# A change to a kernel

A Trainium2 kernel in Tile. Each change is traced through the code before it is run; then its result is given, and at the end why.

## The inputs

From the reference program:

~~~python
D_MODEL = 1024
BATCH = 1
SEQ = 2048
DEPTH = 1
HEAD_DIM = 64
N_ATTN_HEADS = 12
ATTN_WIDTH = N_ATTN_HEADS * HEAD_DIM
N_FOURIER_GROUPS = 4
FOURIER_GROUP_DIM = 64
FOURIER_WIDTH = N_FOURIER_GROUPS * FOURIER_GROUP_DIM
MIX_WIDTH = ATTN_WIDTH + FOURIER_WIDTH
IN_PROJ_WIDTH = 3 * ATTN_WIDTH + FOURIER_WIDTH
DILATED_PATTERNS = ((128, 1), (512, 4), (2048, 16))
N_REL_BUCKETS = 32
REL_MAX_DISTANCE = 1024
D_FF = 2816
CONV_WIDTH = 3
EPS = 1e-6
NEG_INF = -1e30
kernel_name = "hymba_dilated_fnet_convglu_block"
_first_inputs = setup_inputs
_narrow_inputs = setup_inputs
~~~

The reference program's inputs, by name, type and shape:

~~~text
x: float32 [1, 2048, 1024]
norm_mix_gain: float32 [1, 1024]
w_in: float32 [1, 1024, 2560]
attn_out_gain: float32 [1, 768]
rel_bias_table: float32 [32, 12]
fourier_w: float32 [1, 4, 64, 64]
fourier_b: float32 [1, 4, 64]
fourier_out_gain: float32 [1, 256]
w_out: float32 [1, 1024, 1024]
norm_ffn_gain: float32 [1, 1024]
w_gate: float32 [1, 1024, 2816]
w_val: float32 [1, 1024, 2816]
conv_w: float32 [1, 3, 2816]
conv_b: float32 [1, 2816]
w_down: float32 [1, 2816, 1024]
final_norm_gain: float32 [1024]
~~~

## The kernel

This version passes the check below. Parts that the changes do not touch are left out, as marked.

~~~python
import math
from contextlib import ExitStack
import numpy as np
import concourse.bass as bass
import concourse.tile as tile
import concourse.bass_isa as bass_isa
from concourse import mybir
F32 = mybir.dt.float32
F16 = mybir.dt.float16
BF16 = mybir.dt.bfloat16
I32 = mybir.dt.int32
AF = mybir.ActivationFunctionType
OP = mybir.AluOpType
AX = mybir.AxisListType.X
PSUM = bass.MemoryType.PSUM
DRAM = bass.MemoryType.DRAM
S = 2048
D = 1024
# ... lines 19 to 21 left out
KT = D // 128
# ... lines 23 to 31 left out
RW = HD + 2
# ... lines 33 to 78 left out
class Staged:
    def __init__(self, block, key, col, tag, queue):
        self.b, self.tag = block, tag
        self.st = block.wst.tile([128, KT, 256], F32, name="wst_v")
        n = IN_W if key == "w_in" else D
# ... lines 84 to 116 left out
class Block:
# ... lines 118 to 197 left out
    def run(self):
        tc, nc, io = self.tc, self.nc, self.io
        with ExitStack() as ctx:
# ... lines 201 to 204 left out
            self.x2_d = self.dram.tile([S, D], F32, name="x2_d")
            self.wst = ec(self.pool("wst", 2))
            with ExitStack() as mid:
# ... lines 208 to 214 left out
                self.gc = ctx.enter_context(self.pool("ga", 1))
# ... lines 216 to 225 left out
    def pool(self, name, bufs, space=None, **kw):
# ... lines 227 to 229 left out
    def gains(self, first):
# ... lines 231 to 243 left out
        yield
# ... lines 245 to 254 left out
        yield
# ... lines 256 to 266 left out
        yield
# ... lines 268 to 278 left out
    def mixer(self):
# ... lines 280 to 283 left out
        with ExitStack() as ctx:
# ... lines 285 to 289 left out
            pv = tc.alloc_tile_pool(name="pv", bufs=1, side="right", reuse_waits="tile")
# ... lines 291 to 311 left out
    def bias_load(self, xr):
        self.hot, tab = [], xr.tile([32, NH], F32, name="tab")
        self.dma(tab, self.io["rel_bias_table"])
        for j in range(3):
            t = xr.tile([128, D], F32, name="x", bufs=4)
# ... lines 317 to 330 left out
    def project(self, pv):
        nc, io, sm = self.nc, self.io, self.small
        xr = self.tc.alloc_tile_pool(name="xr", bufs=1, side="right", reuse_waits="tile")
        uT = self.uT = [self.fu.tile([128, 2, S], F16, name=f"uT{j}") for j in range(2)]
        rows, stat, W = {}, {}, {}
        def load(c, js=range(4), queue=nc.sync):
            for j in js:
                rows.setdefault(c, []).append(xr.tile([128, D], F32, name="x", bufs=4))
                queue.dma_start(rows[c][j], sub(io["x"], (4 * c + j) * 128 * D, [[D, 128], [1, D]]))
        def squares(c, js):
            if js[0] == 0:
                stat[c] = sm.tile([128, 4], F32, name="xss")
            for j in js:
                sq = xr.tile([128, D], BF16, name="sq")
                nc.scalar.activation(sq, rows[c][j], AF.Square, accum_out=stat[c][:, j:j + 1])
        def norm(c, js):
            r = self.rstd(stat[c][:, js[0]:js[-1] + 1], D, "xr", width=4)
# ... lines 348 to 354 left out
        def fourier_in(c, j):
            o, sl, js = self.mmtile(), slice(c * 512, (c + 1) * 512), slice(j * 128, (j + 1) * 128)
            w = W["f"]
# ... lines 358 to 366 left out
        next(gains)
# ... lines 368 to 372 left out
        next(gains)
# ... lines 374 to 376 left out
        next(gains)
# ... lines 378 to 397 left out
        def first_f():
            self.finv = self.const.tile([128, 1], F32, name="finv")
            nc.vector.tensor_copy(self.finv, wf.inv)
            wf.split(halves(W["f"]))
        def bound_f():
            W["f"] = xr.tile([128, 2, KT, 256], F16, name="wf")
            wf.bound(W["f"][:, 0]).root()
        def next_load():
            W["1"] = self.staged("w_in", 2 * AW + 256, "w1")
        def next_split():
            W["1"] = W["1"].split(halves(pv.tile([128, 2, KT, 256], F16, name="w_v")))
        gains = self.gains(False)
        at(0, "V", 0, bound_f, *(lambda k=k: half_turn(k, 1) for k in range(KT)))
        at(0, "V", 1, lambda: next(gains), lambda: self.qk_load(0), lambda: load(1), wf.scale, first_f)
        at(0, "V", 2, self.qk_bound)
        at(0, "V", 3, lambda: self.qk_scale(0), lambda: self.qk_split(0, False), lambda: self.qk_split(1), lambda: next(gains))
# ... lines 414 to 420 left out
        at(0, "U", 1, lambda: next(gains), lambda: self.channel_load(xr))
        at(1, "V", 1, lambda: self.channel_map(xr))
        at(2, "V", 1, lambda: self.fourier_tables(range(2)))
        for n, steps in ((0, ((1, "V", 0), (1, "V", 2), (1, "V", 3), (1, "Q", 2), (1, "Q", 8), (2, "V", 0), (2, "V", 2),
# ... lines 425 to 427 left out
            for a in steps:
                at(*a, lambda out=out: next(out))
        self.wo_steps = out
        at(2, "V", 3, next_load)
        at(2, "Q", 4, lambda: W["1"].top().unit())
        at(2, "Q", 8, lambda: W["1"].scale())
# ... lines 434 to 439 left out
        for c in range(4):
# ... lines 441 to 455 left out
            for q in range(16):
                next(qk)()
# ... lines 458 to 463 left out
        return W["1"]
# ... lines 465 to 534 left out
    def qk_units(self, p):
# ... lines 536 to 561 left out
        for c in range(S // 512):
            for i in range(2):
                for k in range(KT):
                    yield lambda c=c, i=i, k=k: part(c, i, k)
# ... lines 566 to 592 left out
        at = lambda n, fn: self.timers.setdefault(40 * p + n, []).append(fn)
# ... lines 594 to 631 left out
    def attention(self, hT):
# ... lines 633 to 635 left out
        for p in range(self.pairs):
# ... lines 637 to 639 left out
            for b in self.order(p):
                for R, groups, fin in self.batches(p, b):
                    for tiles, h, t0, done in groups:
                        for fn in self.timers.pop(self.G, []):
                            fn()
                        us = [u for u in (next(fill, None) for _ in range(self.share(p, count))) if u]
# ... lines 646 to 648 left out
                        if p + 2 == self.pairs and count == 40:
                            assert next(fill, None) is None
# ... lines 651 to 656 left out
                            next(self.fourier)
# ... lines 658 to 670 left out
    def batches(self, p, b):
        at = self.at
        if b == 0:
            for q4 in range(4):
                R = at.tile([128, 4, 2, RW], F32, name="R0", bufs=7)
# ... lines 676 to 681 left out
                yield R, groups, None
        elif b == 1:
            for rho in range(4):
                R = at.tile([128, 4, 2, RW], F32, name="R", bufs=4)
# ... lines 686 to 689 left out
                yield R, groups, lambda R=R, rho=rho: self.rows_dma(R, self.acc_d[1], p * S * 2 * RW, 2 * RW, 4, rho,
                                                                    0, slice(0, 3), 3, out=True)
        else:
            for g in range(4):
                R = at.tile([128, 4, 2, RW], F32, name="R", bufs=4)
                tiles = [(16, 4 * g + j, None) for j in range(4)]
                yield R, [(tiles, h, 0, h == 1) for h in range(2)], lambda R=R, g=g: self.dma(
# ... lines 697 to 759 left out
    def group(self, p, h, b, tiles, R, t0):
        nc, at, ps = self.nc, self.at, self.ps
# ... lines 762 to 813 left out
        def sums():
# ... lines 815 to 836 left out
        return scores, expo, turn, rest, sums, rows
# ... lines 838 to 849 left out
        nc, at, sm = self.nc, self.at, self.small
# ... lines 851 to 876 left out
    def channel_map(self, xr):
        nc, io, sm = self.nc, self.io, self.small
        ch, wb = self.ch, self.wb
        cwf = xr.tile([128, D], BF16, name="sq").bitcast(F32).rearrange("p (a b n) -> p a b n", a=2, b=2)
# ... lines 881 to 899 left out
    def fourier(self, uT, pv, w1):
# ... lines 901 to 911 left out
        G = fp.tile([128, 16, 256], F32, name="G")
        X = [G[:, r] for r in range(9)]
        Y = [None] + [G[:, 8 + r] for r in range(1, 8)]
        A, B, M = OP.add, OP.subtract, OP.mult
# ... lines 916 to 935 left out
        def gather(i):
            g, r = gs.pop(i), R[i]
            if i == 0:
                stt(X[0], fb, self.kap[:, 1:2], g[:, :256], op0=M, op1=A)
            elif i == 1:
                nc.scalar.activation(X[8], g[:, :256], AF.Copy)
                tt(X[0], X[0], X[8], op=A)
                stt(X[8], X[8], -2.0, X[0], op0=M, op1=A)
# ... lines 944 to 946 left out
            else:
                m = gs.pop("m")
                tt(X[r], g[:, :256], m[:, :256], op=A)
                tt(Y[r], g[:, 256:], m[:, 256:], op=B)
                r = 8 - r
                if r in (1, 2, 3):
                    tt(X[r], X[r], X[8 - r], op=A)
                    stt(X[8 - r], X[8 - r], -2.0, X[r], op0=M, op1=A)
                    tt(Y[r], Y[r], Y[8 - r], op=B)
                    stt(Y[8 - r], Y[8 - r], 2.0, Y[r], op0=M, op1=A)
# ... lines 957 to 967 left out
        for i in range(-1, 16):
# ... lines 969 to 984 left out
            for n, fn in ((1, lambda: next(wo)), (3, w2_load), (5, lambda: next(wo)), (7, lambda: w2[0].top().unit()),
                          (9, lambda: next(wo)), (11, lambda: w2[0].scale()), (13, w2_split)):
                if i == n:
                    fn()
        dft = self.dft16(fp, X, Y)
        norm = {}
        def more():
            if next(dft, None):
# ... lines 993 to 1003 left out
        for n in range(len(vs)):
# ... lines 1005 to 1012 left out
            if n == 14:
# ... lines 1014 to 1017 left out
                yield "rows"
            if n == 18:
                yield "loaded"
        for fn in todo:
            fn()
    def dft16(self, fp, X, Y):
# ... lines 1024 to 1027 left out
        A, B, M = OP.add, OP.subtract, OP.mult
# ... lines 1029 to 1044 left out
        E, M1, M2, M3 = X[:5], Y[1], Y[2], Y[3]
# ... lines 1046 to 1050 left out
        yield
# ... lines 1052 to 1060 left out
        yield
        ends(2, C2, S2)
        ends(6, b, M2)
        O0, O1, O2, O3 = X[8], X[7], X[6], X[5]
        P1, P2, P3, Y4 = Y[7], Y[6], Y[5], Y[4]
# ... lines 1066 to 1073 left out
        yield
# ... lines 1075 to 1085 left out
        yield
# ... lines 1087 to 1119 left out
    def out_weights(self, pool, n):
        nc, sm = self.nc, self.small
        if n == 0:
            self.p_d = self.dram.tile([S, D], F32, name="p_d")
            self.wo_d = self.dram.tile([128, 2, KT, D], F16, name="wo_d")
# ... lines 1125 to 1127 left out
        yield
        for i in range(2):
            st[i].top(am[:, i:i + 1])
            if i == 0:
                yield
        nc.vector.tensor_tensor(am[:, 0:1], am[:, 0:1], am[:, 1:2], op=OP.max)
        m = self.all_max(am[:, 0:1], "wo")
        yield
# ... lines 1136 to 1140 left out
        yield
        for i in range(4):
# ... lines 1143 to 1146 left out
            yield
    def fourier_out(self):
# ... lines 1149 to 1155 left out
        def load(t):
            out[t] = self.wst.tile([128, KT, 256], F32, name="wst_v").rearrange("p (j k) n -> p j (k n)", j=2)
            self.dma(out[t], sub(io["x"], t * 128 * D, [[D, 128], [128 * D, 2], [1, D]]))
        def part(t, n):
# ... lines 1160 to 1168 left out
            if n == 1 and t % 2 == 1:
                src = out.pop(t0)
                self.after(1, lambda: self.dma(sub(self.p_d, t0 * 128 * D, [[D, 128], [128 * D, 2], [1, D]]), src))
        load(0)
        yield
        for t in range(16):
            for n in range(2):
                yield lambda t=t, n=n: part(t, n)
            if t == 3:
                self.wo = self.wp.tile([128, 2, 6, D], F16, name="wo")
# ... lines 1179 to 1216 left out
    def out_proj(self):
# ... lines 1218 to 1220 left out
        with ExitStack() as ctx:
# ... lines 1222 to 1225 left out
            gain = op.tile([128, D], F32, name="gain")
            self.dma(gain, sub(io["norm_ffn_gain"], 0, [[0, 128], [1, D]]))
            def load(n):
                x = op.tile([128, D], F32, name="x2", bufs=3)
                self.tok_dma(x, n, self.p_d, D, queue=nc.scalar)
# ... lines 1231 to 1239 left out
            def h_square(n, ss):
                self.tok_dma(xs[n], n, self.x2_d, D, out=True, queue=nc.scalar)
                st[n] = op.tile([128, 2, D], F16, name="hst", bufs=2)
                nc.scalar.activation(st[n][:, 0].bitcast(BF16), xs[n], AF.Square, scale=D ** -0.5, accum_out=ss)
            def h_norm(n, r):
                hs[n] = h = op.tile([128, D], F32, name="h2", bufs=2)
# ... lines 1246 to 1255 left out
            load(0)
            load(1)
            for n in range(N + 1):
                if n + 3 < N:
                    self.m_load(n + 3)
                if n < N:
                    products(n, 0)
                    products(n, 1)
                if n in (4, 7, 9, 10, 11, 12):
                    self.W0 = next(w0)
                if n:
                    add(n - 1, 1)
                ss = sm.tile([128, 2], F32, name="mss")
                cols = slice(0 if n + 2 < N else 1, 2 if n else 1)
                if n + 2 < N:
                    self.m_square(n + 2, ss[:, 0:1])
                if n:
                    h_square(n - 1, ss[:, 1:2])
                r = self.rstd(ss[:, cols], 1, "xr", width=2)
                tt(r, r, self.ginv[:, 4 + cols.start:4 + cols.stop], op=OP.mult)
                if n:
                    h_norm(n - 1, r[:, cols.stop - cols.start - 1:cols.stop - cols.start])
                if n + 2 < N:
                    self.m_parts(n + 2, r[:, 0:1])
                if n < N:
                    add(n, 0)
                if n:
                    parts(st[n - 1], hs[n - 1])
                if n + 2 < N:
                    self.m_turn(n + 2)
                if n:
                    h_turn(n - 1)
                if n + 2 < N:
                    load(n + 2)
        self.wp.release()
    def glu(self):
        tc, nc, io = self.tc, self.nc, self.io
        H = S // 2
        self.a_d = self.dram.tile([NF, 128, S], F32, name="a_d")
        self.a_max = self.gc.tile([128, 3, NF], F32, name="a_max")
        nc.vector.memset(self.a_max[:, 2], 0.0)
        self.wmax = self.gc.tile([128, NF], F32, name="wmax")
        self.winv = self.gc.tile([128, NK], F32, name="winv")
        self.wscl = self.gc.tile([128, NK], F32, name="wscl")
        h = self.h2T
        with ExitStack() as ctx:
            ec = ctx.enter_context
            T = ec(self.pool("T", 1, side="right")).tile([128, 3, 2, 4, H], F16, name="T")
            gp = self.gp = ec(self.pool("gp", 1))
            ps = self.psC = ec(self.pool("psC", 1, PSUM))
            B = {"11": h[:, :, 0:4, :H], "12": h[:, :, 0:4, H:], "21": h[:, :, 4:8, :H], "22": h[:, :, 4:8, H:]}
            B.update(T1=T[:, 0], T2=T[:, 1], T3=T[:, 2], T4=B["12"])
            self.A1 = gp.tile([128, 7, 2, 4, 128], F16, name="A1")
            W = {0: self.W0, 1: [*self.glu_weights(1, True)][-1]}
            def prod(n, a, b, first=True, last=True, again=False, halves=None):
                for cs in ((0,), (1,)) if halves else ((0, 1),):
                    n = halves[cs[0]] if halves else n
                    for k in range(4):
                        for (x, y) in ((0, 0), (0, 1), (1, 0)):
                            for c in cs:
                                sl = slice(c * 512, (c + 1) * 512)
                                nc.tensor.matmul(bank[n][:, sl], A[:, a, x, k], B[b][:, y, k, sl],
                                                 start=first and k == 0 and (x, y) == (0, 0),
                                                 stop=last and k == 3 and x == 1, skip_group_check=again)
            go, ga = [ec(self.pool(n, 1)) for n in ("go", "gact")]
            sums = self.h_sums(ga, B)
            add, sub_ = OP.add, OP.subtract
            tt_ = nc.vector.tensor_tensor
            weights = lambda j: [*self.glu_weights(j, j < 2)][-1]
            past = None
            for j in range(NF):
                gt, val = [go.tile([128, S], F32, name=n) for n in ("gt", "val")]
                bank = {n: ps.tile([128, H], F32, name=n) for n in "XYZW"}
                A, inv = W.pop(j)
                if j < 2:
                    for b1, b2, col in (("11", "21", "XZ"), ("12", "22", "YW")):
                        for n, a, b in ((col[0], 0, 1), (col[1], 3, 2)):
                            prod(n, a, b1, last=False)
                            prod(n, b, b2, first=False)
                    if past:
# ... lines 1336 to 1344 stand in the diff
                u1, u2 = gt[:, H:], val[:, H:]
                prod("X", 0, "11")
                p1 = ga.tile([128, H], F32, name="p1")
                nc.scalar.activation(p1, bank["X"], AF.Copy)
                past()
                if j == 2:
                    self.down_scale(gp, 1)
                if end:
                    self.down_scale(gp, j)
                prod("Y", 4, "T2")
# ... lines 1355 to 1360 stand in the diff
                else:
                    W[j + 1] = weights(j + 1)
                prod("Z", 3, "T1")
                tt_(u1, bank["Z"], u1, op=add)
                if end:
                    self.gate(j, t, gt, cw, 0, H - 1)
                else:
                    self.down_scale(gp, j)
                prod("W", 6, "22")
                tt_(u1, bank["W"], u1, op=add)
                if not end:
                    past = self.glu_act(ga, j, gt, val, inv)
                    prod("Y", 5, "T3", first=False, again=True)
                    tt_(u2, bank["Y"], p1, op=add)
                    prod("W", 2, "T4")
                    tt_(val[:, :H], u2, bank["W"], op=sub_)
                    tt_(u2, bank["Z"], u2, op=add)
                    continue
                self.gate(j, t, gt, cw, H - 1, S)
                nc.scalar.activation(t[:, H:], t[:, H:], AF.Copy, scale=inv[:, 1:2])
                prod("Y", 5, "T3", first=False, again=True)
                tt_(u2, bank["Y"], p1, op=add)
                tt_(p1, bank["Z"], u2, op=add)
                nc.gpsimd.tensor_tensor(p1, p1, t[:, H:], op=OP.mult)
                bank["V"] = ps.tile([128, H], F32, name="X")
                prod("W", 2, "T4", halves="WV")
                for c in range(2):
                    sl = slice(c * 512, (c + 1) * 512)
                    tt_(val[:, sl], u2[:, sl], bank["WV"[c]][:, sl], op=sub_)
                    self.value(j, c, t, val, inv, sl, sl)
                self.at0 = [self.half() for i in range(2)]
                for i in range(2):
                    self.dma(self.at0[i], self.a_d[NK * i][:, :512])
                self.value(j, 2, None, p1, inv, slice(0, H), slice(H, S))
    def h_sums(self, ga, B):
        nc = self.nc
        H = S // 2
        v, g = nc.vector.tensor_tensor, nc.gpsimd.tensor_tensor
# ... lines 1399 to 1405 stand in the diff
            return t
        def out(dst, t, eng):
            nc.scalar.activation(dst[0], t, AF.Copy)
            eng(dst[1], t, dst[0], op=S_)
        def two():
# ... lines 1411 to 1416 stand in the diff
            v(t2, t2, b[k]["22"][1], op=A_)
            out(b[k]["T2"], t2, v)
            out(b[k]["T1"], t1, g)
        yield
        for n, x, y, eng in (("T3", "22", "12", v), ("T4", "T2", "21", g)):
# ... lines 1422 to 1428 stand in the diff
        for i, key, k0, n in ((0, "w_gate", 0, 8), (2, "w_val", 4, 4), (3, "w_val", 0, 4)):
            nc.sync.dma_start(f[:, i:i + n // 4].rearrange("p s (k n) -> p (s k) n", n=128),
                              sub(io[key], k0 * 128 * DFF + j * 128, [[DFF, 128], [128 * DFF, n], [1, 128]]))
        yield
        am = sm.tile([128, 2], F32, name="am_g")
        for i in range(2):
            nc.vector.tensor_reduce(am[:, i:i + 1], f[:, 2 * i:2 * i + 2].rearrange("p s n -> p (s n)"), axis=AX,
                                    op=OP.max, apply_absolute_value=True)
            yield
        am = self.all_max(am, "wg", 2)
        yield
        s, inv = self.pow2(am, 12, "wg", 2, reduced=True)
        nc.vector.tensor_scalar(inv, inv, self.ginv[:, 3:4], None, op0=OP.mult)
        for i in range(2):
            nc.vector.tensor_scalar(f[:, 2 * i:2 * i + 2], f[:, 2 * i:2 * i + 2], s[:, i:i + 1], None, op0=OP.mult)
        yield
        A = (self.A1 if j % 2 else self.A0)
        if plain:
            self.parts(A[:, :4], f)
        else:
            g = self.wst.tile([128, KT, 256], F32, name="wst_v").rearrange("p (s k) n -> p s (k n)", s=4)
            tt = nc.vector.tensor_tensor
            tt(g[:, 0], f[:, 3], f[:, 2], op=OP.add)
            tt(g[:, 1], g[:, 0], f[:, 0], op=OP.subtract)
            tt(g[:, 2], f[:, 0], f[:, 3], op=OP.subtract)
            tt(g[:, 3], f[:, 1], g[:, 1], op=OP.subtract)
            self.parts(A[:, :3], f[:, :3])
            self.parts(A[:, 3:], g)
        yield A, inv
    def parts(self, dst, src):
        hi, lo = [dst[:, :, x].rearrange("p s k n -> p s (k n)") for x in range(2)]
        self.nc.scalar.activation(hi, src, AF.Copy)
        self.nc.gpsimd.tensor_tensor(lo, src, hi, op=OP.subtract)
    def half(self):
        return self.gc.tile([128, 512], F32, name="half", bufs=3)
    def conv_w(self, j, inv):
        cw = self.small.tile([128, 3], F32, name="cw3")
        self.nc.vector.tensor_scalar(cw, self.vec[:, R_CW + j:R_CB:NF], inv[:, 0:1], None, op0=OP.mult)
        return cw
    def gate(self, j, t, gt, cw, a, b):
        nc = self.nc
        stt = nc.vector.scalar_tensor_tensor
        nc.scalar.activation(t[:, a:b], gt[:, a:b], AF.Identity, scale=cw[:, 1:2],
                             bias=self.vec[:, R_CB + j:R_CB + j + 1])
        a1, b1 = max(a, 1), min(b, S - 1)
        stt(t[:, a1:b], gt[:, a1 - 1:b - 1], cw[:, 0:1], t[:, a1:b], op0=OP.mult, op1=OP.add)
        stt(t[:, a:b1], gt[:, a + 1:b1 + 1], cw[:, 2:3], t[:, a:b1], op0=OP.mult, op1=OP.add)
        nc.scalar.activation(t[:, a:b], t[:, a:b], AF.Silu)
    def value(self, j, x, t, v, inv, sl, tok):
        nc = self.nc
        if t is not None:
            nc.vector.scalar_tensor_tensor(v[:, sl], v[:, sl], inv[:, 1:2], t[:, tok], op0=OP.mult, op1=OP.mult)
        nc.vector.tensor_reduce(self.a_max[:, x, j:j + 1], v[:, sl], axis=AX, op=OP.max, apply_absolute_value=True)
        self.dma(self.a_d[j][:, tok], v[:, sl])
    def glu_act(self, go, j, gt, val, inv):
        t = go.tile([128, S], F32, name="act", bufs=2)
        self.gate(j, t, gt, self.conv_w(j, inv), 0, S)
        def rest():
            for x in (1, 0):
                hs = slice(x * S // 2, (x + 1) * S // 2)
                self.value(j, x, t, val, inv, hs, hs)
        return rest
    def down_scale(self, gp, j):
        nc = self.nc
        st = gp.tile([128, D], F32, name="dws")
        nc.sync.dma_start(st, sub(self.io["w_down"], j * 128 * D, [[D, 128], [1, D]]))
        nc.vector.tensor_reduce(self.wmax[:, j:j + 1], st, axis=AX, op=OP.max, apply_absolute_value=True)
        if j == NF - 1:
            m = self.small.tile([128, NK], F32, name="am_d")
            nc.vector.tensor_tensor(m, self.wmax[:, :NK], self.wmax[:, NK:], op=OP.max)
            s, inv = self.pow2(m, 12, "wd", NK)
            nc.vector.tensor_copy(self.winv, inv)
            nc.vector.tensor_copy(self.wscl, s)
    def down_load(self, k):
        f = self.wst.tile([128, KT, 256], F32, name="wst_v").rearrange("p (s k) n -> p s (k n)", s=4)
        self.dma(f.rearrange("p (i s) n -> p i (s n)", i=2),
                 sub(self.io["w_down"], k * 128 * D, [[D, 128], [NK * 128 * D, 2], [1, D]]))
        return f
    def down_parts(self, k, f, o, b12):
        for d, src in ((o[:, 0], f[:, 0]), (b12, f[:, 1]), (o[:, 1:3], f[:, 2:])):
# ... lines 1509 to 1540 left out
    def down(self):
        tc, nc, io, sm = self.tc, self.nc, self.io, self.small
        with ExitStack() as ctx:
# ... lines 1544 to 1583 left out
            def x_tile(t):
                x = dp.tile([128, D], F32, name="xd", bufs=2)
                self.dma(x, sub(self.x2_d, t * 128 * D, [[D, 128], [1, D]]))
# ... lines 1587 to 1592 left out
            def scale(ss, xs):
                r = self.rstd(ss, D, "xr")
                for i, x in enumerate(xs):
                    stt(x, x, r[:, i:i + 1], fg, op0=OP.mult, op1=OP.mult)
            def store(ts, xs):
                for t, x in zip(ts, xs):
                    self.dma(sub(io["out"], t * 128 * D, [[D, 128], [1, D]]), x)
# ... lines 1600 to 1622 left out
            for k in range(NK):
                for i in range(2):
# ... lines 1625 to 1638 left out
                    if i == 0 and k + 1 < NK:
                        b12[k + 1] = other().bitcast(F16).rearrange("p (x n) -> p x n", x=2)
                        w[k + 1] = dp.tile([128, 7, 2, 512], F16, name=f"wd{k + 1}")
                        g = dp.tile([128, 4, 512], F32, name="sums")
                        self.down_sums(fs[k + 1], g)
                        self.down_parts(k + 1, fs.pop(k + 1), w[k + 1], b12[k + 1])
                    elif i == 0:
# ... lines 1646 to 1648 left out
                        fg = dp.tile([128, 4, 512], F32, name="sums").rearrange("p s n -> p (s n)")[:, :D]
                        self.dma(fg, sub(io["final_norm_gain"], 0, [[0, 128], [1, D]]))
# ... lines 1651 to 1698 left out
            def combine(p, d):
                p1, p6, p7, p5, p3, p2, p4 = p
                onto = lambda d, q, v, s=unit: stt(d, q, s, v, op0=OP.mult, op1=OP.add)
                u, v, z, y = d
                nc.scalar.activation(u, p1, AF.Copy, scale=unit)
# ... lines 1704 to 1711 left out
            def last(t, x, p):
                lo, hi = slice(0, 512), slice(512, 1024)
                x2, x1 = x
                p1, p6, p7, p5, p3, p2, p4 = p
# ... lines 1716 to 1719 left out
                nc.scalar.activation(u, p1, AF.Copy, scale=unit)
# ... lines 1721 to 1739 left out
                r = self.rstd(sv, D, "xr")
# ... lines 1741 to 1743 left out
                for sl, q in ((hi, nc.sync), (lo, nc.scalar)):
                    for i, xi in enumerate((x2, x1)):
                        q.dma_start(sub(io["out"], (t + i) * 128 * D + sl.start, [[D, 128], [1, 512]]), xi[:, sl])
# ... lines 1747 to 1772 left out
def kernel(**inputs):
# ... lines 1774 to 1782 left out
    io["out"] = nc.dram_tensor("out", (1, S, D), F32, kind="ExternalOutput").ap()
# ... lines 1784 to 1786 left out
~~~

## The check

Each version is built for the chip and then run in the instruction-level simulator with its race detector on. The run must end, and the outputs must be finite and agree with the reference within bounds. A version can fail by a data race, a semaphore race, a deadlock, NaN or inf, wrong values, a read of memory that it has not written, or a refusal by the build. The simulator fills memory that was never written with NaN and refuses most reads of bytes that still belong to an earlier tile. Tile gives a tile its slot at its first write; tiles of one tag take their slots in the order in which the code first writes them, while other ready work may be reordered; a deadlock over slots is found when the kernel is built. The race detector takes semaphore waits and drains, with what follows from them, as order. Queue order serves between TensorE's matmuls and transposes, except in the row-tile case below; on another engine it does not order a compute instruction's write after an earlier compute instruction's read, whatever the distance. It also counts as data races, when nothing orders them, two engines on one PSUM bank and 32-partition quadrant, reads included; two matmuls from different row tiles of one tiling mode into one bank and quadrant; and two Pool instructions in which different Q7 cores both read or both write the same 16 partitions, the cores being counted from each operand's start partition. A wait on an engine's compute instruction covers its earlier compute instructions. Most reads of SBUF or PSUM bytes last written under another tensor's name are refused, padding included.

## Change 1, to the kernel above

~~~diff
--- before.py
+++ after.py
@@ -1336,9 +1336,12 @@
                         past()
                         W[2] = weights(2)
                         self.down_scale(gp, 0)
-                    next(sums)
-                    for n, d in (("X", gt[:, :H]), ("Z", val[:, :H]), ("Y", gt[:, H:]), ("W", val[:, H:])):
+                    for i, n, d in ((0, "X", gt[:, :H]), (0, "Z", val[:, :H]), (1, "Y", gt[:, H:]), (0, "W", val[:, H:])):
+                        if i:
+                            next(sums)
                         nc.scalar.activation(d, bank[n], AF.Copy)
+                    if j == 0:
+                        next(sums)
                     past = self.glu_act(ga, j, gt, val, inv)
                     continue
                 end = j == NF - 1
@@ -1355,6 +1358,8 @@
                 tt_(u1, bank["Y"], p1, op=add)
                 prod("X", 1, "21", first=False, again=True)
                 nc.scalar.activation(gt[:, :H], bank["X"], AF.Copy)
+                if j == 2:
+                    next(sums)
                 if end:
                     self.down_first()
                     t, cw = ga.tile([128, S], F32, name="act", bufs=2), self.conv_w(j, inv)
@@ -1399,7 +1404,7 @@
         A_, S_ = OP.add, OP.subtract
         b = [{n: [B[n][:, y, k] for y in range(2)] for n in B} for k in range(4)]
         def diff(t, x, y):
-            d = ga.tile([128, H], F32, name="p1")
+            d = self.gp.tile([128, D], F32, name="dws")
             v(t, x[0], y[0], op=S_)
             g(d, x[1], y[1], op=S_)
             v(t, t, d, op=A_)
@@ -1411,6 +1416,8 @@
             t = ga.tile([128, S], F32, name="act", bufs=2)
             return t[:, :H], t[:, H:]
         for k in range(4):
+            if k == 3:
+                yield
             t1, t2 = two()
             diff(t1, b[k]["12"], b[k]["11"])
             v(t2, b[k]["22"][0], t1, op=S_)
@@ -1422,7 +1429,7 @@
             for k in range(0, 4, 2):
                 for i, t in enumerate(two()):
                     out(b[k + i][n], diff(t, b[k + i][x], b[k + i][y]), eng)
-        yield
+            yield
     def glu_weights(self, j, plain):
         nc, io, sm = self.nc, self.io, self.small
         f = self.wst.tile([128, KT, 256], F32, name="wst_v").rearrange("p (s k) n -> p s (k n)", s=4)
~~~

### Trace

1. The hunks in order.
   - First hunk: the evacuation loop of the `j < 2` branch becomes a loop over `(i, n, d)`. `next(sums)` moves from before the loop to just before bank Y is copied, and an extra `next(sums)` follows the loop when `j == 0`.
   - Second: in the `j >= 2` path, `next(sums)` when `j == 2`, after the copy of bank X to `gt[:, :H]`.
   - Third: the temporary `d` of `diff` leaves pool `ga`, tag `p1`, for pool `gp`, tag `dws`, shape `[128, D]`.
   - Fourth: `if k == 3: yield` at the top of the T1/T2 loop.
   - Fifth: the last `yield` is indented into the T3/T4 loop.

2. Does the number of `next` calls match the yields? The generator yields before k=3 (1), after the k loop (2, the context line `yield`), after T3 (3) and after T4 (4). Calls: j=0 makes one inside the loop, at `i` = 1, and one after it. j=1 makes one inside, and the `j == 0` test fails. j=2 makes one. That is four, and j=3 to 21 make none. No StopIteration arises and no part is left unrun.

3. What is emitted where:
   - j=0, before the copy of Y: T1 and T2 for k=0,1,2.
   - j=0, after the copy of W: T1 and T2 for k=3.
   - j=1, before the copy of Y: all k of T3.
   - j=2: all k of T4.

4. Who reads each product operand first? The first reader of T2 is `prod("Y", 4, "T2")` at j=2, then `prod("Z", 3, "T1")`, `prod("Y", 5, "T3", ...)` and `prod("W", 2, "T4")`. T1 and T2 are complete at j=0 and T3 at j=1. T4 is emitted after `prod("X", 1, "21", ...)`, while its reader comes after the Z product, the W product with `"22"`, and the Y product. In code order every write precedes its first read, and Tile derives the waits from that order.

5. T4 is `B["12"]`, that is `h[:, :, 0:4, H:]`. Is anything that still needs the old `12` placed after the overwrite? Readers are the j=0 and j=1 products `("12", "22", "YW")`, the T1 sums `diff(t1, b[k]["12"], b[k]["11"])` at j=0, and T3 (`"22"` minus `"12"`) at j=1. At j=2 the products before the sums use `11`, `T2` and `21`; afterwards `T1`, `22`, `T3` and `T4`. None reads the old block. The T4 sums read `T2` and `21`, neither of which is overwritten. The delay by one trip only moves the overwrite further from the old readers. The write after TensorE's reads crosses engines and is a tracked dependency of the `h` tile.

6. Would the old `p1` have been blocked at j=2? There `p1` holds the copy of bank X until `tt_(u2, bank["Y"], p1, op=add)` near the end of the trip, so a second one-buffer `p1` would wait for a reader later in the code. The diff takes `d` from `dws` instead. Is `dws` free at each call?
   - j=0: no `down_scale` has run.
   - j=1: `self.down_scale(gp, 0)` precedes the sums; its tile is written by DMA and last read by `tensor_reduce`.
   - j=2: `self.down_scale(gp, 1)` likewise precedes them, and `self.down_scale(gp, j)` comes after.
   
   Each `d` is written by `g(d, x[1], y[1], ...)` and last read by `v(t, t, d, op=A_)` before the next `dws` tile. One slot cycles without a tile held across another.

7. Shape and name: `D` = 1024 and `H = S // 2` = 1024, both F32, so `d` is 4096 bytes per partition and fills the same `dws` slot. `self.gp` is set by `gp = self.gp = ec(self.pool("gp", 1))` before the first `next`. The operands `x[1]`, `y[1]` are `[128, 1024]` F16 in SBUF, legal for GpSimd, which touches no PSUM here. `p1` remains in `ga` for j >= 2, so space does not grow.

8. Can the two `act` slots lock? Each `two()` takes one `act` tile, finished by the `out` calls that follow. At j=0 four such tiles come, then the one of `glu_act`. At j=1, `past()` runs before the sums, so the held tile of j=0 already has its last readers; T3 takes two in turn. At j=2, the printed `past()` sits before the Y product, hence before T4's two tiles, and `glu_act` of j=2 comes after them. At no request are both slots held by tiles whose last reader is later in the code. This closes.

9. Is there a cycle through the ACT queue, now that sums stand between the copies of Z and Y? ScalarE is strict FIFO per the Trainium skill on TensorE. The `out` copies wait on DVE and Pool sums of `h`, and those wait on nothing that the Y or W copies produce. `glu_act`, which needs the full `gt`, is emitted after them. At j=2 the `out` copies into `12` wait for the j=1 Y and W products, which are earlier on TensorE and need only banks copied out at j=0. No edge runs backwards.

10. PSUM: the moved copies still read the same banks X, Z, Y, W into the same destinations. Each bank at j+1 is a new tile of the one-slot tag, released by its copy; the delay adds time, not a conflict. The sums touch SBUF only. The PSUM page of the Trainium skill asks for ordering by bank and quadrant between engines; the copy and the next matmul keep their tile dependency.

11. Python names: `i`, `n`, `d` are reused loop variables; `prod` takes `n` as its own parameter, and the later `for i in range(2)` rebinds `i`. The `continue` still follows `past = self.glu_act(...)`. The `if k == 3` yield precedes `two()`, so no tile is held across it.

12. Forecast: the riskiest new access is the T4 overwrite of `B["12"]` at j=2 together with the `dws` temporary. The first closes because `12` has no reader after T3 at j=1 and T4's reader `prod("W", 2, "T4")` follows; the second closes because `v(t, t, d, op=A_)` ends each `d` before the next `down_scale`. The values computed are the same as before, so a pass is expected.

Verdict before the run: it passes the check (chance of passing: 94 in 100).

### Result

The version passed the check.

## Why change 1 passed

A near version deadlocked:

~~~text
DeadlockException: Deadlock detected!
Tile p1_16151 (needed by I-16153, InstTensorTensor from kernel.py::1409) is waiting for a slot of tag 'p1' (without tag= or offset=, a tile's tag is its name) of pool 'gact' (bufs=1); all of that tag's slots are held by p1_16089.
If the tiles on a line above must be live at the same time, raise bufs= for their tag or give some of them another tag.
  line 1791, in kernel: with tile.TileContext(nc) as tc:
~~~

From that version to this one:

~~~diff
--- before.py
+++ after.py
@@ -1405,5 +1405,5 @@
         b = [{n: [B[n][:, y, k] for y in range(2)] for n in B} for k in range(4)]
         def diff(t, x, y):
-            d = ga.tile([128, H], F32, name="p1")
+            d = self.gp.tile([128, D], F32, name="dws")
             v(t, x[0], y[0], op=S_)
             g(d, x[1], y[1], op=S_)
~~~

The place most likely to break is the T4 part, which this change moves into trip j=2. There `nc.scalar.activation(p1, bank["X"], AF.Copy)` has already filled the only `p1` slot, and its last reader, `tt_(u2, bank["Y"], p1, op=add)` after `prod("Y", 5, "T3", ...)`, stands later than the new `next(sums)`. A second `p1` inside `diff` would wait on that reader, while code order places the reader behind the sums.

The near version did exactly this: `p1_16151`, wanted by an InstTensorTensor in `diff`, waited for tag `p1` of pool `gact` (bufs=1), held by `p1_16089`. That the holder is the bank X copy of j=2 is likely; the message gives only the tile name. The only differing line, `d = self.gp.tile([128, D], F32, name="dws")`, takes the slot from another tag. Its earlier user at j=2, `self.down_scale(gp, 1)`, ends in a `tensor_reduce` before the sums, and `self.down_scale(gp, j)` comes after them.

The rule comes from the message: a tile waits while all slots of its tag are held. The data order also holds: T4 overwrites `B["12"]` after its last old reader and before `prod("W", 2, "T4")`.

On a chip. No chip run of this version is shown, and a pass in the simulator leaves that open.

The trace in hindsight. The forecast was right, and for the real reason. Step 6 decided it: it saw that an old `p1` would wait on a later reader at j=2, and checked `dws` at all three trips. Steps 2 to 5 recount correctly: four yields, four calls.

Step 9 is false in "those wait on nothing that the Y or W copies produce". At j=1 the second `act` tile of T3 reuses a slot that `glu_act` filled at j=0 from `gt`, which the j=0 Y copy wrote in part. Those copies are earlier on the queue, so there is still no cycle.

The result settles the slot doubts of steps 6 and 8. Step 7 rested in part on left-out lines: the F16 type and SBUF place of `h`, which is `self.h2T`, are not printed.

To carry over. When a generator's work is moved to another loop trip, check each one-buffer tag it takes against tiles already written there whose last reader comes later in the code.
